# A change to a kernel

A Trainium2 kernel in raw Bass. Each change is traced through the code before it is run; then its result is given, and at the end why.

## The inputs

From the reference program:

~~~python
D_MODEL = 1024
BATCH = 1
SEQ = 256
DEPTH = 1
MEM_LEN = 256
BLOCK = 128
WINDOW = 128
EPS = 1e-6
DA_HEADS = 8
DA_HEAD_DIM = 64
DA_V_DIM = 2 * DA_HEAD_DIM
WA_HEADS = 16
WA_KV_HEADS = 4
WA_HEAD_DIM = 64
XA_HEADS = 4
XA_HEAD_DIM = 256
N_BRANCH = 3
DA_QK_W = DA_HEADS * 2 * DA_HEAD_DIM
DA_V_W = DA_HEADS * DA_V_DIM
WA_Q_W = WA_HEADS * WA_HEAD_DIM
WA_KV_W = WA_KV_HEADS * WA_HEAD_DIM
XA_W = XA_HEADS * XA_HEAD_DIM
GATE_W = N_BRANCH * D_MODEL
IN_WIDTHS = (DA_QK_W, DA_QK_W, DA_V_W, WA_Q_W, WA_KV_W, WA_KV_W, XA_W, GATE_W)
IN_W = sum(IN_WIDTHS)
N_EXPERTS = 16
EC_FACTOR = 2
D_EXPERT = 2048
LAMBDA_STD = 0.1
DEPTH_2 = 2
N_MIXERS = 2
HEAD_DIM = 64
N_HEADS = D_MODEL // HEAD_DIM
MIX_WIDTH = N_HEADS * HEAD_DIM
N_KV_A = max(1, N_HEADS // 8)
N_KV_B = max(1, N_HEADS // 4)
MOBA_BLOCK = 256
MOBA_TOPK = 3
MOBA_Q_CHUNK = 16
ROPE_THETA = 10000.0
NORM_EPS = 1e-5
NEG = -1e30
N_LAYERS_A = (DEPTH_2 + 1) // 2
N_LAYERS_B = DEPTH_2 // 2
DEPTH_3 = 2
D_FF = 2816
def setup_inputs(seed=0):
    out = dict(first_inputs(seed))
    for name, value in second_inputs(seed + 1).items():
        if name != "x":
            out[name + "_2"] = value
    for name, value in third_inputs(seed + 2).items():
        if name != "x":
            out[name + "_3"] = value
    return out
def setup_inputs(seed=0):
    import zlib
    import numpy as np
    out = dict(_drawn_inputs(seed))
    spreads = {}
    factors = {'mem_norm_g': 2.672, 'da_lambda_k2': 4.067}
    for name, (base, spread) in spreads.items():
        noise = np.random.default_rng([zlib.crc32(name.encode()), seed]).standard_normal(out[name].shape)
        drawn = base * np.exp(spread * noise) if base else spread * noise
        out[name] = __import__('jax').numpy.asarray(drawn.astype(out[name].dtype))
    for name, factor in factors.items():
        out[name] = (out[name] * factor).astype(out[name].dtype)
    return out
~~~

## The kernel

This version passes the check below. Parts that the changes do not touch are left out, as marked.

~~~python
from contextlib import ExitStack
import numpy as np
import concourse.bass as bass
from concourse import mybir
F32 = mybir.dt.float32
FR = mybir.dt.float32r
ALU = mybir.AluOpType
ACT = mybir.ActivationFunctionType
AX = mybir.AxisListType
P = 128
T = 256
D = 1024
# ... lines 13 to 23 left out
for _n, _c in (("attn_norm_g", 8), ("mem_norm_g", 8), ("ffn_norm_g", 8), ("final_norm_g", 8), ("norm_g_2", 16),
# ... lines 25 to 93 left out
class Count:
    def __init__(self, sem):
        self.sem, self.n, self.at, self.dry = sem, 0, {}, True
    def inc(self, *names):
# ... lines 98 to 100 left out
        return self.sem, 1
    def mark(self, name):
        assert self.at.setdefault(name, self.n) == self.n, name
    def val(self, name):
        return self, self.at.get(name, 0) if self.dry else self.at[name]
class Landed:
    def __init__(self, sem):
        self.sem, self.n = sem, 0
    def one(self):
        self.n += 16
        return self.sem, 16
class Met:
    def __init__(self):
        self.seen = {}
    def new(self, *marks):
        for count, v in marks:
            if v > self.seen.get(count, 0):
                self.seen[count] = v
                yield count.sem, v
# ... lines 120 to 129 left out
    def next(self):
        self.i += 1
        return self.ids[(self.i - 1) % len(self.ids)]
class Load:
    def __init__(self, parts, n=0):
        self.parts, self.n, self.slot, self.value, self.pair = parts, n, None, None, None
        self.before, self.pair_before = [], None
# ... lines 137 to 145 left out
def run(g):
    for _ in g:
        pass
# ... lines 149 to 165 left out
class Program:
    def __init__(self, nc, A, out, ctx):
        self.A, self.out = A, out
        def sb(name, cols):
            return ctx.enter_context(nc.sbuf_tensor(name, [P, cols], F32))
        def sem(name):
            return ctx.enter_context(nc.semaphore(name))
# ... lines 173 to 181 left out
        self.xw, self.ptw, self.tw = self.U_(41, 3), self.U_(44, 1), self.U_(45, 2)
        self.late = self.U_(40, 3)
        self.ps = ctx.enter_context(nc.psum_tensor("ps", [P, 8, 512], F32))
        self.pe, self.act = Count(sem("tensor_wrote")), Count(sem("scalar_wrote"))
        self.dve, self.pool = Count(sem("vector_wrote")), Count(sem("gpsimd_wrote"))
# ... lines 187 to 192 stand in the diff
        self.stored = sem("output_stored")
        self.WH, self.WL = [self.R_(u, 2) for u in (0, 4, 8, 12, 12, 18)], [self.R_(u, 2) for u in (2, 6, 10, 14, 16, 20)]
        self.XP = (self.R_(8, 2), self.R_(10, 2))
        sm = self.sm
        self.SINK, self.NSINK = sm[:, 0:32], sm[:, 288:320]
        self.LAM = sm[:, 32:288].rearrange("p (a b) -> p a b", a=4)
        self.LV = sm[:, 320:328]
        self.ST = sm[:, 384:512].rearrange("p (r c) -> p r c", r=4)
        self.RSTD, self.SM2 = sm[:, 512:768], sm[:, 768:1024]
        self.CB = self.cst[:, NFIRST:NFIRST + BIG]
# ... lines 203 to 209 stand in the diff
            i += 1
        assert u + n <= PARTS[i + 1]
        return tensors[i][:, (u - PARTS[i]) * U:(u + n - PARTS[i]) * U]
    def U_(self, u, n):
# ... lines 214 to 216 left out
    def B(self, i, n=1):
        return self.U_(12 + 2 * i, 2 * n)
# ... lines 219 to 224 left out
    def V(self, name, i=0):
        o = VEC[name][0] + i
        return self.vec[:, o:o + 1]
    def bank(self, name):
        return self.ps[:, self.where.get(name, 0), :]
    def plan(self):
        A = self.A
        self.loads, self.at = [], {}
        slots, rows = list(range(4)), lambda src: src.rearrange("(k p) n -> p k n", p=P)
        count, pairs, in_unit, in_pair, ring, landed = [0], [0], {}, {}, [0, 1], {}
        def add(parts, n=0):
            load, q = Load(parts, n), len(self.loads)
            load.slot = slots[count[0] % len(slots)]
            count[0] += 1
            unit, size = PLACES[load.slot]
            units = range(unit, unit + size, 2)
            load.before = sorted({in_unit[u] for u in units if u in in_unit})
            in_unit.update((u, q) for u in units)
            landed[load.slot] = landed.get(load.slot, 0) + 16 * len(parts)
            load.value = (self.landed[load.slot], landed[load.slot])
            if n:
                load.pair = ring[pairs[0] % len(ring)]
                pairs[0] += 1
                load.pair_before = in_pair.get(load.pair)
                in_pair[load.pair] = q
            self.loads.append(load)
# ... lines 251 to 277 left out
        columns("daq", W1, 0, 1024)
# ... lines 279 to 294 left out
        for x in range(16):
# ... lines 296 to 310 left out
            else:
                for j in range(2):
                    add([(lambda s: s, A["w_exp_down"][x, 8 * j * P:8 * (j + 1) * P, :].rearrange("(p r) n -> p (r n)", r=8))])
                continue
# ... lines 315 to 368 left out
    def slot_opens(self, slot):
        unit = PLACES[slot][0]
# ... lines 371 to 382 left out
    def base(self, q):
        return self.U_(*PLACES[self.loads[q].slot])
    def pair_w(self, q):
        load = self.loads[q]
        return self.WH[load.pair][:, 0:load.n], self.WL[load.pair][:, 0:load.n]
    def pair_free(self, q, h):
        before = self.loads[q].pair_before
        at = self.at
        stage = {at["ffn00.in"] + 2: "final2", at["ffn00.in"] + 3: "final2"}
        if q in (at["qa0"], at["k0"]):
            return [self.pe.val(("raw", self.expert_last[4 * self.loads[q].pair]))]
        if q in stage:
            return self.over(stage[q])
        if self.loads[q].pair == 5:
            return [self.pe.val(("used", self.x3_readers[q], 1))]
        if q == at["o0"]:
            return [self.dve.val(("final1", "o", 7))]
        if 0 <= q - at["rwkv.o"] < 4:
            return [[self.pe.val(("used", before, h))], [self.pe.val(("ps", "W2", 1, 1))], [self.pe.val("chunks"), self.pool.val("vb0")],
                    [self.pe.val("chunks")]][q - at["rwkv.o"]]
        if q in (at["sgu.out"] + 6, at["sgu.out"] + 7):
            return [self.pe.val(("ps", "mix", 7)), self.dve.val(("mix", 7))]
        return [self.pe.val(("used", before, h))] if before is not None else []
    def over(self, stage):
        return [c.val(("over", stage)) for c in (self.pe, self.act, self.dve, self.pool)]
    def end(self, count, stage):
        count.mark(("over", stage))
    def halves(self, name):
# ... lines 411 to 417 stand in the diff
                for w in S.new(self.dve.val("lam_sums")):
                    e.wait_ge(*w)
                e.dma_start(self.WR, A["w_router"].rearrange("(k p) n -> p k n", p=P)).then_inc(*self.router_in.one())
            for b in load.before:
                if self.loads[b].n:
                    for w in S.new(self.act.val(("hi", b, 1)), self.dve.val(("lo", b, 1))):
# ... lines 424 to 427 left out
            if not load.before and load.slot >= 4:
                for w in S.new(*self.slot_opens(load.slot)):
                    e.wait_ge(*w)
            if q == self.at["rwkv.o"] + 1:
                for w in S.new(self.pe.val(("ps", "Gt", 5, 1, 1))):
# ... lines 433 to 438 stand in the diff
            elif q == 3:
                e.dma_start(self.sm[:, 0:16], A["wa_sink"].partition_broadcast(P)).then_inc(*self.rest_in.one())
                e.dma_start(self.sm[:, 16:32], A["sinks_a_2"].partition_broadcast(P)).then_inc(*self.rest_in.one())
                for i, n in enumerate(("da_lambda_q1", "da_lambda_k1", "da_lambda_q2", "da_lambda_k2")):
                    e.dma_start(self.LAM[:, i, :], A[n].partition_broadcast(P)).then_inc(*self.rest_in.one())
                for c in (slice(NFIRST, TABLES.start), slice(TABLES.stop, NCONST)):
                    e.dma_start(self.cst[:, c], A["consts"][:, c]).then_inc(*self.rest_in.one())
            elif q == self.at["qb0"]:
                for w in S.new(self.pe.val(("ps", "moe15", 3))):
                    e.wait_ge(*w)
                e.dma_start(self.cst[:, TABLES], A["consts"][:, TABLES]).then_inc(*self.tables_in.one())
# ... lines 450 to 456 left out
    def a_ahead(self, e, q):
        for i in (q, q + 1):
            if i < self.a_next or i >= len(self.loads) or not self.loads[i].n:
                continue
            self.a_next = i + 1
            for h in range(2):
                self.a_hi(e, i, h)
# ... lines 464 to 470 stand in the diff
        for i in range(self.a_next - 1, q):
            self.a_ahead(e, i)
# ... lines 473 to 479 stand in the diff
    def v_upto(self, e, q):
        for i in range(self.v_next - 1, q):
            self.v_ahead(e, i)
    def v_ahead(self, e, q):
        for i in (q, q + 1):
            if i < self.v_next or i >= len(self.loads) or not self.loads[i].n:
                continue
# ... lines 487 to 536 left out
    def t_proj(self, e, name, n, x, ready, ring, freed, in_last=None):
        for c in range(n):
            yield from self.t_fm(e, name, c, self.at[name] + c, x, ready, ring, freed, in_last if c == n - 1 else None)
# ... lines 540 to 654 left out
    def v_bound(self, e, name, banks, old, scale, rows, rows_landed, pair, ahead=None):
# ... lines 656 to 668 left out
        def scaled(tt):
# ... lines 670 to 676 left out
            for f in range(2):
# ... lines 678 to 680 left out
                e.scalar_tensor_tensor(out=X[:, tt, c], in0=X[:, tt, c], scalar=mv[:, 0:1], in1=g[:, c], op0=ALU.subtract,
                                       op1=ALU.mult).then_inc(*dve.inc(n("gained", f)))
# ... lines 683 to 686 left out
                for w in self.Vw.new(dve.val(n("gained", f)), dve.val(n("rstd"))):
# ... lines 688 to 737 left out
    def a_copy_rows(self, dst):
        def evacuate(e, name, load):
            for c, tt, v in self.halves_of(load):
# ... lines 741 to 755 left out
    def by_dve(self, name):
        return lambda c: [(self.dve, ("out", name, c))]
    def t_rms(self, e, name, tmp, ring, fs=range(8), first=True, last=True):
        if first:
            self.rms_free = self.take(ring.next(), name, (self.act, (name, "sd")))
        for n, f in enumerate(fs):
            added = self.pool.val((name, "sum")) if f < 2 and name != "n1" else self.act.val((name, "sq", f // 2))
# ... lines 763 to 768 left out
    def g_sum(self, e, name, tmp, j, last=False):
        to, v = F(tmp)[:, 0:2, :], F(tmp)[:, 2 * j:2 * j + 2, :]
        for w in self.Gw.new(self.act.val((name, "sq", 0)), self.act.val((name, "sq", j)), *([self.pool.val((name, "sum", self.summed))] if self.summed else [])):
# ... lines 772 to 774 left out
    def a_square(self, e, name, src, tmp, j, ready):
        for w in self.Aw.new(*ready):
            e.wait_ge(*w)
        v = slice(2 * j, 2 * j + 2)
        e.activation(F(tmp)[:, v, :], F(src)[:, v, :], ACT.Square).then_inc(*self.act.inc((name, "sq", j)))
    def a_squares_of(self, name, src, tmp, ready=()):
        def evacuate(e, proj, c):
            if c:
                self.a_square(e, name, src, tmp, c - 1, [self.dve.val(("out", proj, c - 1)), *ready])
# ... lines 784 to 797 left out
    def v_normed(self, e, name, src, dst, gain, pair=None, dst_ready=()):
        for f in range(10):
            if f < 8:
                for w in self.Vw.new(self.dve.val((name, "rstd")), *dst_ready):
                    e.wait_ge(*w)
                e.scalar_tensor_tensor(out=F(dst)[:, f, :], in0=F(src)[:, f, :], scalar=self.V(*gain(f)), in1=self.RSTD,
# ... lines 804 to 811 left out
    def a_split(self, e, name, src, pair, ready, fs=range(8), scale=1.0):
# ... lines 813 to 816 left out
    def v_split(self, e, name, src, pair, fs=range(8), scale=1.0):
        for f in fs:
            for w in self.Vw.new(self.act.val((name, "h", f))):
                e.wait_ge(*w)
            hi, lo, s = f_(F(pair[0])[:, f, :]), F(pair[1])[:, f, :], F(src)[:, f, :]
            done = self.dve.inc((name, "l", f))
            if scale == 1.0:
                e.tensor_tensor(lo, s, hi, ALU.subtract).then_inc(*done)
            else:
                e.scalar_tensor_tensor(out=lo, in0=s, scalar=scale, in1=hi, op0=ALU.mult, op1=ALU.subtract).then_inc(*done)
    def t_to_tm(self, e, name, src, ring, ready, act_alone=False):
# ... lines 828 to 850 left out
    def t_to_fm(self, e, name, src, ring, ready, freed, js=range(4)):
# ... lines 852 to 1039 left out
    def mix_places(self):
        B, R = self.B, self.R
# ... lines 1042 to 1044 left out
        self.daq, self.dak, self.dav, self.waq, self.mk, self.mv, self.xaq = B(3), B(4), B(5), B(6), B(9), B(8), B(1)
        self.wak, self.wav = F(B(7)[:, 0:512], 2), tm(B(7)[:, 1024:1536])
        self.odt, self.merged = B(0), B(5)
        self.xg = both(self.pr(5, 6), F)
        self.op, self.xp2, self.mgp = self.pr(3, 4), self.pr(6, 0), (self.R_(18, 2), self.R_(44, 2))
        self.NLAM, self.SUBG = self.LV[:, 5:6], self.LV[:, 6:7]
# ... lines 1051 to 1060 stand in the diff
            e.wait_ge(*w)
        next(dak)
        self.t_rms(e, "mem", self.B(9), KB, (0, 1))
        run(dak)
        run(self.t_rows(e, "dav", H, self.halves("n1"), KB, self.rows_by(act, "dav")))
# ... lines 1066 to 1078 left out
        def dense_a():
            yield from self.t_proj(e, "mk", 4, mp, self.halves("mem"), DB, self.by_act("mk"))
            yield from self.t_rows(e, "mv", mp, self.halves("mem"), DB, self.rows_by(act, "mv"))
            yield from self.t_proj(e, "waq", 4, H, self.halves("n1"), DB, self.by_act("waq"))
            yield from self.t_proj(e, "wak", 1, H, self.halves("n1"), DB, self.by_act("wak"))
            yield from self.t_proj_tm(e, "wav", 256, H, self.halves("n1"), DB, self.by_act("wav"))
            yield from self.t_proj(e, "xaq", 4, H, self.halves("n1"), DB, self.by_act("xaq"))
        weave(self.t_attention(e, "da", 8, self.score_pair(lambda i: F(self.daq)[:, i, :], lambda i: F(self.dak)[:, i, :]),
                               1, da_values, da_scores), dense_a(), 26, 37)
        self.end(self.pe, "wa_in")
        def dense_b():
            yield from self.t_rows(e, "gate0", H, self.halves("n1"), DB, self.rows_by(act, "gate0"))
            for js in ((0, 1), (2, 3)):
                self.t_to_fm(e, "oda", tm(self.odt), DB, [self.dve.val("oda")],
                             lambda j: [(act, ("oda", "h", 2 * j)), (self.dve, ("oda", "l", 2 * j))], js)
                yield
            yield from self.t_rows(e, "da_o", both(self.op, F), self.halves("oda"), DB, self.rows_by(self.dve, "da_o"))
            yield from self.t_rows(e, "gate1", H, self.halves("n1"), DB, self.rows_by(act, "gate1"))
# ... lines 1097 to 1117 left out
        def dense_c():
            yield from self.t_rows(e, "gate2", H, self.halves("n1"), DB, self.rows_by(act, "gate2"))
            yield from self.t_rows(e, "wa_o", both(self.op, F), self.halves("wa"), DB, self.rows_by(self.dve, "wa_o"))
# ... lines 1121 to 1125 left out
        for n, step in enumerate(self.t_rows(e, "xa_o", both(self.xp2, F), self.halves("xa"), DB, self.rows_by(self.dve, "xa_o"))):
# ... lines 1127 to 1129 left out
        OUT = Ring(0, 1, 2, 3)
        self.t_fm_two(e, "out", self.at["out"], both(self.mgp, F), self.halves("merged"), OUT, self.by_dve("out"), lambda: merged(1))
        for c in range(2, 4):
            run(self.t_fm(e, "out", c, self.at["out"] + c, both(self.mgp, F), self.halves("merged"), OUT, self.by_dve("out"),
                          (lambda: self.t_rms(e, "ffn", self.CB, Ring(4), (0, 1), last=False)) if c == 3 else None))
# ... lines 1135 to 1149 stand in the diff
        self.a_upto(e, 1)
        daq, dak = self.a_proj(e, "daq", 4), self.a_proj(e, "dak", 4, self.a_copy(F(self.dak)))
        for step in range(7):
            next(daq)
            if step in (2, 4, 6):
                self.a_normed(e, "n1", self.B(8), self.XP, {2: (0, 1, 2), 4: (3, 4, 5), 6: (6, 7)}[step])
        for w in self.Aw.new(self.rest_all, self.dve.val("lam_sums")):
            e.wait_ge(*w)
        e.activation(self.LV[:, 2:4], self.LV[:, 0:2], ACT.Exp).then_inc(*act.inc("lam_exp"))
        for j in range(4):
            self.a_square(e, "mem", self.B(0), self.B(9), j, [self.pe.val(("ps", "n1"))])
        self.a_sqrt_table(e)
        run(daq)
        for c in range(4):
            next(dak)
            if c == 0:
                for w in self.Aw.new(self.dve.val(("out", "daq", 3))):
# ... lines 1167 to 1171 left out
        run(self.a_proj(e, "dav", 4, self.a_copy_rows(tm(self.dav))))
# ... lines 1173 to 1197 left out
        def gate(dst, ready=()):
            def evacuate(e, name, load):
                for c, tt, v in self.halves_of(load):
# ... lines 1201 to 1239 left out
        run(self.a_proj(e, "xa_o", 4))
# ... lines 1241 to 1243 left out
        merged_hi((2, 3))
        run(self.a_proj(e, "out", 4, self.a_squares_of("ffn", self.x, self.CB)))
        self.end(act, "mix")
    def v_mix(self, e):
# ... lines 1248 to 1267 stand in the diff
        def q_out(e, name, c):
            for w in self.Vw.new(self.pe.val(("ps", name, c)), dve.val(("n1", "rstd"))):
                e.wait_ge(*w)
            e.scalar_tensor_tensor(out=F(self.daq)[:, 2 * c:2 * c + 2, :], in0=it(self.bank((name, c))), scalar=0.125,
                                   in1=self.RSTD.unsqueeze(1).broadcast_to((P, 2, T)), op0=ALU.mult, op1=ALU.mult).then_inc(*dve.inc(("out", name, c)))
            for step in range(4 if c < 2 else 2 if c == 2 else 0):
                next(n1, None)
        daq, dak = self.v_proj(e, "daq", 4, q_out), self.v_proj(e, "dak", 4)
        for step in range(5):
            next(daq)
        for w in self.Vw.new(self.rest_all):
# ... lines 1279 to 1286 left out
        run(daq)
# ... lines 1288 to 1293 left out
        e.tensor_scalar(LV[:, 6:7], self.V("da_subln_g"), 1.0 - LAM_INIT, None, ALU.mult).then_inc(*dve.inc("subg"))
# ... lines 1295 to 1297 left out
        mem = self.v_normed(e, "mem", self.B(0), self.B(8), lambda f: ("mem_norm_g", f), self.pr(6, 7),
                            [self.act.val(("n1", "h", 7)), dve.val(("n1", "l", 7))])
# ... lines 1300 to 1305 left out
        run(mem)
        run(self.v_proj(e, "dav", 4))
# ... lines 1308 to 1330 left out
        def oda_split(js):
            for j in js:
                hi, lo = (F(v)[:, 2 * j:2 * j + 2, :] for v in self.op)
                for w in self.Vw.new(self.act.val(("oda", "h", 2 * j))):
                    e.wait_ge(*w)
                e.scalar_tensor_tensor(out=lo, in0=it(self.bank(("oda", j))), scalar=self.SUBG, in1=f_(hi), op0=ALU.mult,
                                       op1=ALU.subtract).then_inc(*dve.inc(("oda", "l", 2 * j), ("oda", "l", 2 * j + 1)))
        def branch(G, gate, add):
            def evacuate(e, name, load):
                for c, tt, v in self.halves_of(load):
# ... lines 1341 to 1345 left out
                for c, tt, v in self.halves_of(load) if add else ():
# ... lines 1347 to 1376 left out
        def merged_lo(js):
            for j in js:
                hi, lo = (F(v)[:, 2 * j:2 * j + 2, :] for v in self.mgp)
                for w in self.Vw.new(self.act.val(("merged", "h", 2 * j))):
                    e.wait_ge(*w)
                e.scalar_tensor_tensor(out=lo, in0=it(self.bank(("merged", j))), scalar=0.5, in1=f_(hi), op0=ALU.mult,
# ... lines 1383 to 1387 left out
        run(xa_o)
# ... lines 1389 to 1392 left out
        def gained(e, name, c):
            residual(e, name, c)
            for f in (2 * c, 2 * c + 1):
                for w in self.Vw.new(dve.val(("out", name, c))):
                    e.wait_ge(*w)
                e.tensor_scalar(F(self.h2)[:, f, :], F(self.x)[:, f, :], self.V("ffn_norm_g", f), None, ALU.mult).then_inc(*dve.inc(("ffn", "o", f)))
        run(self.v_proj(e, "out", 4, gained))
        self.end(dve, "mix")
    def v_residual(self, X):
        def evacuate(e, name, c):
            d = X[:, 2 * c:2 * c + 2, :]
            for w in self.Vw.new(self.pe.val(("ps", name, c))):
                e.wait_ge(*w)
# ... lines 1406 to 1412 stand in the diff
        for stage in ("da_in", "wa_in", "xa_in"):
            self.end(self.pool, stage)
        self.end(self.pool, "xo_in")
        self.end(self.pool, "merged")
        for j in range(1, 3):
# ... lines 1418 to 1420 left out
        B, SM2 = self.B, self.SM2
# ... lines 1422 to 1434 left out
    def t_moe(self, e):
# ... lines 1436 to 1440 left out
        for r in range(2):
            for j in range(4):
# ... lines 1443 to 1445 left out
                for w in self.Tw.new(*free, dve.val(("ffn", "o", k)), (self.router_in, 16)):
# ... lines 1447 to 1495 left out
        for x in range(16):
# ... lines 1497 to 1501 left out
            for i in range(8 // rows):
                for bb in (ba, bu):
                    for r in range(rows):
                        k = rows * i + r
                        for j in range(4):
                            for w in self.Tw.new(self.loads[q].value, dve.val(("xe", x // 4, 0)) if k < 4 else act.val(("xe", x // 4, 1)), *free):
                                e.wait_ge(*w)
                            t = e.matmul(ps[32 * j:32 * j + 32, bb, :], XE[:, k, c:c + 32], k_(self.base(q), rows)[:, r, 512 * j:512 * j + 512],
# ... lines 1510 to 1524 left out
            for i in range(4 if x in (0, 15) else 8):
                for w in self.Tw.new(*free, dve.val(("moe prod", x))):
                    e.wait_ge(*w)
                if x in (0, 15):
                    t = e.transpose(ps[:, b, i * P:(i + 1) * P], S1[:, i:i + 4 * P - 3:4], self.IDN)
                    continue
# ... lines 1531 to 1538 left out
            for j in range(loads):
                for r in range(rows):
                    for c in range(2):
                        o = 64 * c + 32 * (r % 2)
                        for w in self.Tw.new((self.row_in[r], 16) if q == self.tail else self.loads[q].value, dve.val(("prodT", x)), *free):
                            e.wait_ge(*w)
                        at = 32 * (loads * r + j)
                        t = e.matmul(ps[o:o + 32, b, :], self.AT_[x % 2][:, at:at + 32],
                                     k_(self.base(q), rows)[:, r, 512 * c:512 * c + 512], start=j == 0 and r < 2, stop=j == loads - 1 and r >= rows - 2)
# ... lines 1548 to 1562 left out
    def a_moe(self, e):
        pe, act = self.pe, self.act
        self.a_sqrt_table(e)
        self.a_square(e, "ffn", self.x, self.CB, 3, [self.dve.val(("out", "out", 3))])
# ... lines 1567 to 1699 left out
    def a_gained_hi(self, e, name, src, hi, gain, j, ready):
        for f in (2 * j, 2 * j + 1):
            for w in self.Aw.new(*ready):
                e.wait_ge(*w)
            e.activation(hi[:, f, :], F(src)[:, f, :], ACT.Copy, scale=gain(f)).then_inc(*self.act.inc((name, "h", f)))
    def v_gained_lo(self, e, name, src, lo, gain, j):
        hi = self.H3[0] if name == "final2" else self.H[0]
        for f in (2 * j, 2 * j + 1):
            for w in self.Vw.new(self.act.val((name, "h", f))):
                e.wait_ge(*w)
            e.scalar_tensor_tensor(out=lo[:, f, :], in0=F(src)[:, f, :], scalar=gain(f), in1=f_(hi[:, f, :]), op0=ALU.mult,
# ... lines 1711 to 1737 left out
    def t_second(self, e):
        DB, OB, RB = Ring(0, 1), Ring(6, 7), Ring(4, 5)
# ... lines 1740 to 1749 left out
        def first_chunk(name, q, ready):
            wp, b = both(self.pair_w(q), k_), DB.next()
# ... lines 1752 to 1761 left out
        for l in range(2):
            nkv, n = (2, 4)[l], "%d" % l
            kd, vt, norm = self.kd(nkv), self.vt(nkv), "norm2" + n
            ready, by_q = self.halves(norm), self.by_act("q" + n)
# ... lines 1766 to 1768 left out
            else:
                run(self.t_fm(e, "q" + n, 0, self.at["qa" + n], H, ready, DB, by_q,
                              lambda: self.t_rms(e, norm, self.B(9), Ring(7), (0, 1, 6, 7))))
            run(self.t_proj(e, "k" + n, 1, H, ready, DB, self.by_act("k" + n)))
            rope("q" + n, F(self.qb), 0, ("out", "q" + n, 0), [])
            run(self.t_fm(e, "q" + n, 1, self.at["qb" + n], H, ready, DB, by_q))
# ... lines 1775 to 1778 left out
            run(self.t_proj_tm(e, "v" + n, 64 * nkv, H, ready, DB, self.by_act("v" + n)))
# ... lines 1780 to 1783 left out
            def dense_z():
                yield from self.t_fm(e, "q" + n, 2, self.q_load(n, 2), H, ready, DB, by_q)
                yield
                yield from self.t_fm(e, "q" + n, 3, self.q_load(n, 3), H, ready, DB, by_q)
# ... lines 1788 to 1791 left out
                yield from self.t_proj(e, "z" + n, 4, H, ready, DB, lambda c: [(dve, ("scaled", "z" + n, c))])
# ... lines 1793 to 1798 left out
            run(self.t_proj(e, "o" + n, 4, both(self.zp, F), self.halves("gated" + n), Ring(0, 1, 3, 4), self.by_dve("o" + n)))
            self.end(self.pe, "layer" + n)
    def a_second(self, e):
        act, dve = self.act, self.dve
        for j in (0, 2, 1, 3):
            self.a_gained_hi(e, "norm20", self.x, self.H[0], lambda f: self.G20[:, f:f + 1], j, [dve.val(("out", "moe15", j)), act.val("w20")])
# ... lines 1805 to 1808 left out
        for j in range(4):
            self.a_square(e, "final1", self.x, self.B(0), j, [])
        for l in range(2):
# ... lines 1812 to 1862 left out
            after, hi = ("final2", self.H3[0]) if l else ("norm21", self.H[0])
            gain = (lambda f: self.V("final_g_2", f)) if l else (lambda f: self.V("norm_g_2", 8 + f))
            def gained(c):
                self.a_gained_hi(e, after, self.x2, hi, gain, c, [dve.val(("out", "o" + n, c))])
                self.a_square(e, after, self.x2, self.B(9), c, [])
            def chunk(e, name, c):
                if c:
                    gained(c - 1)
                if c == 3:
                    self.a_ahead(e, self.at["ffn00.in"] if l else self.at["qa1"])
            run(self.a_proj(e, "o" + n, 4, chunk))
            self.end(act, "layer" + n)
            gained(3)
            self.a_sqrt_table(e)
        self.end(act, "final2")
    def v_second(self, e):
# ... lines 1879 to 1892 left out
        for l in range(2):
# ... lines 1894 to 1899 left out
            for w in self.Vw.new(dve.val((norm, "rstd")), (self.tables_in, 16)):
# ... lines 1901 to 1918 left out
            def own_norm():
                if l == 0:
# ... lines 1921 to 1923 left out
                    for f in range(8):
                        for w in self.Vw.new(dve.val(("final1", "rstd"))):
                            e.wait_ge(*w)
                        e.scalar_tensor_tensor(out=F(self.x2)[:, f, :], in0=F(self.x)[:, f, :], scalar=self.V("final_norm_g", f), in1=self.SM2,
# ... lines 1928 to 1992 left out
            gain = (lambda f: self.V("final_g_2", f)) if l else (lambda f: self.V("norm_g_2", 8 + f))
            residual = self.v_residual(F(self.x2))
            def gained(c):
                self.v_gained_lo(e, after, self.x2, lo, gain, c)
                for f in (2 * c, 2 * c + 1) if l else ():
                    e.tensor_scalar(F(self.B(6))[:, f, :], F(self.x2)[:, f, :], gain(f), None, ALU.mult).then_inc(*dve.inc((after, "u", f)))
            def chunk(e, name, c):
                if c:
                    gained(c - 1)
# ... lines 2002 to 2004 left out
            run(self.v_proj(e, "o" + n, 4, chunk))
            self.end(dve, "layer" + n)
            gained(3)
        self.end(dve, "final2")
    def third_places(self):
        B, sm = self.B, self.sm
# ... lines 2011 to 2039 left out
    def a_ffn(self, e, name):
        act = self.act
        self.end(act, name + ".in")
        q, o, hi = self.at[name + ".in"], self.at[name + ".out"], F(self.ffn_pair[0], 22)
        def rounded(c):
            for w in self.Aw.new(self.pe.val(("ps", name, "t", c)), *self.over(name + ".in")):
                e.wait_ge(*w)
            e.activation(hi[:, 2 * c:2 * c + 2, :], it(self.bank((name, "t", c))), ACT.Copy).then_inc(*act.inc((name, "h", c)))
# ... lines 2048 to 2061 left out
    def v_ffn(self, e, name):
        dve = self.dve
        self.end(dve, name + ".in")
        q, o, hi, lo = self.at[name + ".in"], self.at[name + ".out"], F(self.ffn_pair[0], 22), F(self.ffn_pair[1], 22)
        def rest(c):
# ... lines 2067 to 2069 left out
            e.tensor_tensor(lo[:, v, :], it(self.bank((name, "t", c))), f_(hi[:, v, :]), ALU.subtract).then_inc(*dve.inc((name, "l", c)))
# ... lines 2071 to 2089 left out
    def t_third(self, e):
# ... lines 2091 to 2098 left out
        final2 = self.halves("final2")
# ... lines 2100 to 2157 left out
    def g_rest(self, e):
        A, pool = self.A, self.pool
# ... lines 2160 to 2164 left out
        def rows(u, i):
            e.dma_start(self.U_(u, 2), A["ln_rows"][i].partition_broadcast(P)).then_inc(*self.rows_in.one())
# ... lines 2167 to 2178 left out
        e.dma_start(self.U_(30, 2), A["b_in_v"].partition_broadcast(P)).then_inc(*self.side[0].one())
        rows(28, 0)
        past("ffn00.in", "sgu_in")
        e.dma_start(self.U_(26, 2), A["sgu_ln_g_3"].partition_broadcast(P)).then_inc(*self.side[0].one())
        e.dma_start(self.U_(28, 2), A["sgu_ln_b_3"].partition_broadcast(P)).then_inc(*self.side[0].one())
        rows(44, 1)
        past("sgu_v")
        e.dma_start(self.U_(8, 2), A["spT"]).then_inc(*self.side[1].one())
        e.dma_start(self.U_(10, 2), A["b_sp"].partition_broadcast(P)).then_inc(*self.side[1].one())
# ... lines 2188 to 2197 left out
        e.dma_start(self.late[:, 0:sum(CT[n] for n in LATE)], A["consts2"]).then_inc(*self.late_in.one())
# ... lines 2199 to 2238 left out
    def a_sgu(self, e):
# ... lines 2240 to 2250 left out
        def gelu(e, name, c):
            for i in range(2):
                for w in self.Aw.new(self.pe.val(("ps", name, c))):
                    e.wait_ge(*w)
                e.activation(self.u[:, 2 * c + i, :], it(self.bank((name, c)))[:, i, :], ACT.Gelu,
                             bias=self.V("sgu_b_in_3", 2 * c + i)).then_inc(*act.inc(*([("gelu_u", c)] if i else [])))
# ... lines 2257 to 2352 left out
        U_, B = self.U_, self.B
# ... lines 2354 to 2418 left out
    def t_rwkv(self, e):
# ... lines 2420 to 2435 left out
        for j in range(4):
            banks = [(b + 1 + 2 * j + n) % 8 for n in range(2)]
            free = [w for n in range(2) for w in self.take(banks[n], ("wa"[n], j), (act, ("wa"[n], j)))]
            for i in range(2):
                f = 2 * j + i
                for n in range(2):
                    for w in self.Tw.new(*free, act.val("z2"), self.loads[q2].value):
# ... lines 2443 to 2447 left out
        def by_head(name, weights, src, freed, ready, ring=FB):
# ... lines 2449 to 2456 left out
        gr = self.t_proj(e, "rwkv.r", 4, both(self.XP, F), self.halves("x0"), FB, self.by_act("rwkv.r"))
        next(gr)
        next(gr)
        by_head("ksq", sel, BV, (act, "knorm_sqrt"), [act.val("ksq"), (self.late_in, 16)])
# ... lines 2461 to 2470 left out
        run(gr)
        pe.mark("r_done")
        gw = k_(self.base(g1)[:, 0:1280])
        for name, c, n in (("z3", 0, P), ("z4", P, 32)):
            b = FB.next()
            free = self.take(b, name, (act, name))
            for k in range(8):
                for w in self.Tw.new(*free, dve.val(("x5", "o", 7)), self.loads[g1].value):
# ... lines 2479 to 2481 left out
        v_halves = self.t_proj_tm(e, "rwkv.v", 1024, both(self.XV, F), self.halves("x2"), Ring(7), self.by_act("rwkv.v"))
        next(v_halves)
        gv = self.base(g2)
        def gate(tt, banks):
            for c, b in banks:
                cc = slice(c * 512, c * 512 + 512)
                free = self.take(b, ("g", tt, c), (act, ("g", tt, c)))
                for w in self.Tw.new(*free, act.val("z4"), self.loads[g2].value):
# ... lines 2490 to 2547 left out
        for lev in range(1, 6):
# ... lines 2549 to 2560 left out
            elif lev == 4:
                run(v_halves)
# ... lines 2563 to 2653 left out
        ready, base = self.bound_ready("gated"), self.at["rwkv.o"]
        for tt in range(2):
# ... lines 2656 to 2664 left out
            for c in range(2):
                q = base + 2 * c
# ... lines 2667 to 2680 left out
    def a_rwkv(self, e):
# ... lines 2682 to 2685 left out
        def rounded(name, src, hi, ready):
            for f in range(8):
                for w in self.Aw.new(dve.val((name, "o", f)), *ready):
                    e.wait_ge(*w)
                e.activation(F(hi)[:, f, :], F(src)[:, f, :], ACT.Copy).then_inc(*act.inc((name, "h", f)))
# ... lines 2691 to 2694 left out
        def k_out(c):
            for i in range(2):
                for w in self.Aw.new(pe.val(("ps", "rwkv.k", c))):
                    e.wait_ge(*w)
                e.activation(F(KK)[:, 2 * c + i, :], self.bank(("rwkv.k", c))[:, i * T:(i + 1) * T], ACT.Copy,
                             scale=self.V("rwkv_k_k_3", 2 * c + i)).then_inc(*act.inc(("kk0", 2 * c + i)))
            out("rwkv.k", c, K_)
        def sigmoids(n, dst):
            for j in range(4):
                for i in range(2):
                    for w in self.Aw.new(pe.val(("ps", n, j))):
                        e.wait_ge(*w)
                    e.activation(F(dst)[:, 2 * j + i, :], self.bank((n, j))[:, i * T:(i + 1) * T], ACT.Sigmoid,
                                 bias=self.V("rwkv_%s0_3" % n, 2 * j + i)).then_inc(*act.inc(*([(n, j)] if i else [])))
# ... lines 2709 to 2739 left out
        for f in range(8):
# ... lines 2741 to 2743 left out
            e.activation(d, d, ACT.Copy, scale=self.V("rwkv_k_a_3", f)).then_inc(*act.inc(("ka", f)))
# ... lines 2745 to 2845 left out
    def v_rwkv(self, e):
# ... lines 2847 to 2858 left out
        def mixed(name, m, f, dst, ready):
            for w in self.Vw.new(dve.val(("shifted", f // 4)), *ready):
                e.wait_ge(*w)
            e.scalar_tensor_tensor(out=F(dst)[:, f, :], in0=XX[:, f, :], scalar=self.V("rwkv_mu_3", 8 * m + f), in1=X[:, f, :],
                                   op0=ALU.mult, op1=ALU.add).then_inc(*dve.inc((name, "o", f)))
        def rest(name, f, src, pair, ready=()):
# ... lines 2865 to 2891 left out
        for w in self.Vw.new((self.late_in, 16)):
# ... lines 2893 to 2962 left out
        masked("N", "ml0", self.T_, "N", [pe.val("r_done"), pe.val(("ps", "z4")), act.val(("hi", v0, 1)), dve.val(("lo", v0, 1))])
# ... lines 2964 to 3105 left out
    def g_rwkv(self, e):
        A, pe, act, dve, pool = self.A, self.pe, self.act, self.dve, self.pool
        m3 = lambda v: v.rearrange("p (a s) -> p a s", s=64)
        for w in self.Gw.new(pe.val("bv_free")):
            e.wait_ge(*w)
        e.dma_start(self.gg, A["rwkv_gn_g_3"].partition_broadcast(P)).then_inc(*self.side[1].one())
        e.dma_start(self.gb, A["rwkv_gn_b_3"].partition_broadcast(P)).then_inc(*self.side[1].one())
        VG, row = tm(self.rkk), lambda v: v.unsqueeze(1).broadcast_to((P, 2, 1024))
        each = lambda v: v.unsqueeze(2).broadcast_to((P, 32, 64))
        for w in self.Gw.new(pe.val(("ps", "bonus_rows")), dve.val("v_centred")):
            e.wait_ge(*w)
        e.tensor_tensor(m3(self.rkk), m3(self.VV), each(self.vmean), ALU.add).then_inc(*pool.inc("vb0"))
        for w in self.Gw.new(pool.val("vb0"), dve.val(("bonus", 1))):
            e.wait_ge(*w)
        e.tensor_tensor(m3(self.rkk), m3(self.rkk), each(self.bonus), ALU.mult).then_inc(*pool.inc("vb1"))
        for w in self.Gw.new(pool.val("vb1"), (self.side[1], 64)):
            e.wait_ge(*w)
        e.tensor_tensor(VG, VG, row(self.gb), ALU.add).then_inc(*pool.inc("vb"))
        for tt in range(2):
            v, g = VG[:, tt, :], tm(self.G_)[:, tt, :]
            for w in self.Gw.new(pool.val("vb"), act.val(("g", tt, 1))):
                e.wait_ge(*w)
            e.tensor_tensor(v, v, g, ALU.mult).then_inc(*pool.inc(("vg", tt)))
            for w in self.Gw.new(pool.val(("vg", tt))):
                e.wait_ge(*w)
            e.tensor_tensor(g, g, self.gg, ALU.mult).then_inc(*pool.inc(("gg", tt)))
# ... lines 3132 to 3138 stand in the diff
        self.summed = None
        self.bank_free = [()] * 8
        self.mix_places()
        self.third_places()
        self.sgu_places()
# ... lines 3144 to 3151 left out
    def scalar(self, e):
        A = self.A
        e.dma_start(self.vec[:, :], A["vecs"]).then_inc(*self.first_in.one())
        e.dma_start(self.cst[:, 0:NFIRST], A["consts"][:, 0:NFIRST]).then_inc(*self.first_in.one())
# ... lines 3156 to 3180 left out
def kernel(**inputs):
    import concourse.bacc as _bacc
    from concourse.bass_utils import run_bass_kernel_spmd as _run
    I = {n: np.asarray(a) for n, a in inputs.items()}
    nc = _bacc.Bacc("TRN2", target_bir_lowering=False, num_devices=1)
    arrays, A = {}, {}
# ... lines 3187 to 3189 left out
        A[name] = nc.dram_tensor("in_" + name, a.shape, mybir.dt.from_np(a.dtype), kind="ExternalInput").ap()
# ... lines 3191 to 3195 left out
        I[n] = np.concatenate([by_head(a[..., :1024], nkv, -1), a[..., 1024:z], by_head(a[..., z:], nkv, -1)], axis=-1)
# ... lines 3197 to 3199 left out
    give("xT", fmaj(I["x"]))
# ... lines 3201 to 3224 left out
~~~

## The check

Each version is built for the chip and then run in the instruction-level simulator with its race detector on. The run must end, and the outputs must be finite and agree with the reference within bounds. A version can fail by a data race, a semaphore race, a deadlock, NaN or inf, wrong values, a read of memory that it has not written, or a refusal by the build. The simulator fills memory that was never written with NaN and refuses most reads of bytes that still belong to an earlier tile. The race detector takes semaphore waits and drains, with what follows from them, as order. Queue order serves between TensorE's matmuls and transposes, except in the row-tile case below; on another engine it does not order a compute instruction's write after an earlier compute instruction's read, whatever the distance. It also counts as data races, when nothing orders them, two engines on one PSUM bank and 32-partition quadrant, reads included; two matmuls from different row tiles of one tiling mode into one bank and quadrant; and two Pool instructions in which different Q7 cores both read or both write the same 16 partitions, the cores being counted from each operand's start partition. A wait on an engine's compute instruction covers its earlier compute instructions. Most reads of SBUF or PSUM bytes last written under another tensor's name are refused, padding included.

## Change 1, to the kernel above

~~~diff
--- before.py
+++ after.py
@@ -187,6 +187,8 @@
         self.landed = [Landed(sem("slot%d_landed" % i)) for i in range(NSLOT)]
         self.first_in, self.rest_in = Landed(sem("first_inputs_landed")), Landed(sem("rest_inputs_landed"))
         self.side = Landed(sem("side_landed")), Landed(sem("side2_landed"))
+        self.x_half_in, self.x_rest_in = Landed(sem("first_half_of_x_landed")), Landed(sem("second_half_of_x_landed"))
+        self.w_half_in = Landed(sem("first_half_of_weights_landed"))
         self.router_in, self.tables_in = Landed(sem("router_landed")), Landed(sem("second_tables_landed"))
         self.late_in, self.rows_in = Landed(sem("late_landed")), Landed(sem("norm_rows_landed"))
         self.row_in = [Landed(sem("last_row%d_landed" % r)) for r in range(4)]
@@ -203,7 +205,8 @@
         self.IDN = self.C("ident")
         self.where = {}
         self.plan()
-        self.first_all, self.rest_all = (self.first_in, 48), (self.rest_in, 16 * 9)
+        self.tables_all, self.half_all = (self.first_in, 32), ((self.x_half_in, 16), (self.w_half_in, 16))
+        self.first_all, self.rest_all = (self.tables_all, (self.x_rest_in, 16)), (self.rest_in, 16 * 9)
     def units_of(self, tensors, u, n):
         i = 0
         while u >= PARTS[i + 1]:
@@ -411,7 +414,10 @@
         return lambda k: (self.act.val((name, "h", k)), self.dve.val((name, "l", k)))
     def sync(self, e):
         S, A = Met(), self.A
-        e.dma_start(self.B(2), A["xT"]).then_inc(*self.first_in.one())
+        e.dma_start(self.B(2)[:, 0:1024], A["xT"][:, 0:1024]).then_inc(*self.x_half_in.one())
+        (view, src), place = self.loads[0].parts[0], self.base(0)
+        e.dma_start(view(place)[:, 0:4, :], src[:, 0:4, :]).then_inc(*self.w_half_in.one())
+        e.dma_start(self.B(2)[:, 1024:2048], A["xT"][:, 1024:2048]).then_inc(*self.x_rest_in.one())
         for q in self.order:
             load = self.loads[q]
             if q == self.at["out"]:
@@ -433,6 +439,9 @@
                     e.wait_ge(*w)
             base = self.base(q)
             for r, (view, src) in enumerate(load.parts):
+                if q == 0:
+                    e.dma_start(view(base)[:, 4:8, :], src[:, 4:8, :]).then_inc(*self.landed[load.slot].one())
+                    continue
                 e.dma_start(view(base), src).then_inc(*(self.row_in[r] if q == self.tail else self.landed[load.slot]).one())
             if q == 1:
                 e.dma_start(self.B(0), A["memT"]).then_inc(*self.rest_in.one())
@@ -464,7 +473,7 @@
     def a_hi(self, e, i, h):
         load, step = self.loads[i], self.loads[i].n // 2
         c = slice(h * step, h * step + step)
-        for w in self.Aw.new(load.value, *self.pair_free(i, h)):
+        for w in self.Aw.new(self.half_all[1] if i == 0 and h == 0 else load.value, *self.pair_free(i, h)):
             e.wait_ge(*w)
         e.activation(self.WH[load.pair][:, c], self.base(i)[:, c], ACT.Copy).then_inc(*self.act.inc(("hi", i, h)))
     def a_upto(self, e, q):
@@ -473,7 +482,7 @@
     def v_lo(self, e, i, h):
         load, step = self.loads[i], self.loads[i].n // 2
         c = slice(h * step, h * step + step)
-        for w in self.Vw.new(load.value, self.act.val(("hi", i, h))):
+        for w in self.Vw.new(self.half_all[1] if i == 0 and h == 0 else load.value, self.act.val(("hi", i, h))):
             e.wait_ge(*w)
         e.tensor_tensor(self.WL[load.pair][:, c], self.base(i)[:, c], f_(self.WH[load.pair][:, c]),
                         ALU.subtract).then_inc(*self.dve.inc(("lo", i, h)))
@@ -1051,10 +1060,13 @@
     def t_mix(self, e):
         DB, KB, OB = Ring(0, 1), Ring(2, 3, 4, 5, 6, 7, 0, 1), Ring(6, 7)
         H, mp, act = self.H, self.mp, self.act
-        for w in self.Tw.new(self.first_all):
+        daq = self.t_proj(e, "daq", 4, self.xg, self.halves("xg"), DB, self.by_dve("daq"))
+        next(daq)
+        next(daq)
+        for w in self.Tw.new(*self.first_all):
             e.wait_ge(*w)
         self.t_rms(e, "n1", self.B(9), KB)
-        run(self.t_proj(e, "daq", 4, self.xg, self.halves("xg"), DB, self.by_dve("daq")))
+        run(daq)
         dak = self.t_proj(e, "dak", 4, H, self.halves("n1"), KB, self.by_act("dak"))
         next(dak)
         for w in self.Tw.new(self.rest_all):
@@ -1135,15 +1147,16 @@
         self.end(self.pe, "mix")
     def a_mix(self, e):
         act = self.act
-        for j in range(4):
-            self.a_square(e, "n1", self.x, self.B(9), j, [self.first_all])
-        gained = lambda j: self.a_gained_hi(e, "xg", self.x, self.xg[0], lambda f: self.V("attn_norm_g", f), j, [])
+        gained = lambda j: self.a_gained_hi(e, "xg", self.x, self.xg[0], lambda f: self.V("attn_norm_g", f), j,
+                                            [self.tables_all, self.half_all[0]] if j < 2 else self.first_all)
         gained(0)
         self.a_hi(e, 0, 0)
         gained(1)
+        gained(2)
         self.a_hi(e, 0, 1)
-        gained(2)
         gained(3)
+        for j in range(4):
+            self.a_square(e, "n1", self.x, self.B(9), j, self.first_all)
         self.a_sqrt_table(e)
         self.a_sd(e, "n1", 1e-6)
         self.a_next = 1
@@ -1248,20 +1261,18 @@
         dve, LV, LAM = self.dve, self.LV, self.LAM
         for eps, column in self.EPS.items():
             e.memset(column, eps).then_inc(*dve.inc(*(["eps"] if eps == 64e-5 else [])))
-        for w in self.Vw.new(self.first_all):
-            e.wait_ge(*w)
         def gained_lo(j):
             for f in (2 * j, 2 * j + 1):
-                for w in self.Vw.new(self.act.val(("xg", "h", f))):
+                for w in self.Vw.new(*([self.tables_all, self.half_all[0]] if j < 2 else self.first_all), self.act.val(("xg", "h", f))):
                     e.wait_ge(*w)
                 e.scalar_tensor_tensor(out=self.xg[1][:, f, :], in0=F(self.x)[:, f, :], scalar=self.V("attn_norm_g", f), in1=f_(self.xg[0][:, f, :]),
                                        op0=ALU.mult, op1=ALU.subtract).then_inc(*dve.inc(("xg", "l", f)))
         gained_lo(0)
         self.v_lo(e, 0, 0)
         gained_lo(1)
+        gained_lo(2)
         self.v_lo(e, 0, 1)
         self.v_next = 1
-        gained_lo(2)
         gained_lo(3)
         self.v_rstd(e, "n1")
         n1 = self.v_normed(e, "n1", self.x, self.B(8), lambda f: ("attn_norm_g", f), self.XP)
@@ -1406,7 +1417,7 @@
             e.tensor_tensor(d, it(self.bank((name, c))), d, ALU.add).then_inc(*self.dve.inc(("out", name, c)))
         return evacuate
     def g_mix(self, e):
-        for w in self.Gw.new(self.first_all):
+        for w in self.Gw.new(*self.first_all):
             e.wait_ge(*w)
         for j in range(1, 4):
             self.g_sum(e, "mem", self.B(9), j, j == 3)
@@ -3132,7 +3143,7 @@
     def begin(self, dry):
         for count in (self.pe, self.act, self.dve, self.pool):
             count.n, count.dry = 0, dry
-        for landed in (*self.landed, *self.row_in, *self.side, self.first_in, self.rest_in, self.late_in, self.rows_in, self.router_in, self.tables_in):
+        for landed in (*self.landed, *self.row_in, *self.side, self.first_in, self.rest_in, self.late_in, self.rows_in, self.router_in, self.tables_in, self.x_half_in, self.x_rest_in, self.w_half_in):
             landed.n = 0
         self.Tw, self.Aw, self.Vw, self.Gw = Met(), Met(), Met(), Met()
         self.a_next = self.v_next = 0
~~~

### Trace

1. The hunks in order.
- Init: adds `x_half_in`, `x_rest_in` and `w_half_in`.
- `tables_all` is `(first_in, 32)`. `half_all` holds two pairs, and `first_all` becomes a tuple of two pairs.
- `sync`: the xT load into B(2) is split at column 1024. Rows k 0..3 of load 0 are issued between the halves.
- `sync` loop: for q == 0 only k 4..7 are loaded, on the slot semaphore.
- `a_hi`, `v_lo`: (0, 0) waits on `w_half_in`.
- `t_mix`: two `next(daq)` come ahead of the `first_all` wait and of `t_rms("n1")`. Banks are DB = 0, 1 and KB starting at 2.
- `a_mix`: the squares into B(9) move behind `gained(3)`, and `gained(2)` moves ahead of `a_hi(0, 1)`.
- `v_mix`: the blanket wait goes, and `gained_lo(2)` moves ahead of `v_lo(0, 1)`.
- `g_mix`: the tuple is starred. `begin`: three counters are added to the reset.

2. Form of the marks. `Met.new` runs `for count, v in marks`, so a nested tuple would break it. The uses of `first_all` are `self.Tw.new(*self.first_all)`, `self.Gw.new(*self.first_all)`, the `ready` argument of `a_square` (which does `new(*ready)`), the same in `a_gained_hi`, and the starred conditional in `gained_lo`. Each yields pairs. `half_all[1]` is passed whole as one pair `(w_half_in, 16)`. Every printed use has the right form.

3. Totals. `first_in` now receives vecs 16 and consts 16 from `scalar`, total 32, and the wait is 32. The Trainium skill's DMA page warns that only a full count proves landing when DMAs share a semaphore; 32 is the full count. `x_half_in`, `x_rest_in` and `w_half_in` each have one DMA and a wait of 16. `rest_in`: memT 1, sinks 2, lambdas 4, consts 2, which is 9, against `16 * 9`. Slot 0: `plan` adds `16 * len(parts)`; with one part that is 16, and the loop still posts one increment per part for q == 0. The first half is counted elsewhere, so `load.value` stays exact. No count is off.

4. Do the weight halves match the column halves? `a_hi` with h = 0 reads columns 0 to step, where step = n // 2. A daq load has 1024/4 = 256 output columns by 8 k-tiles, so n = 2048 and step = 1024. `rows` gives `p k n`, and `view(place)[:, 0:4, :]` in k-major order covers 4 * 256 = 1024 columns. `columns` itself is left out, but `pair_w` read through `k_` in `first_chunk` shows the k-major layout. Split (0, 0) reads only what `w_half_in` guards. Split (0, 1) reads 1024 to 2047, guarded by `load.value`. Match.

5. Do the x halves match? `F(self.x)[:, f, :]` covers columns 256f to 256f+255. `gained(0)` and `gained(1)` use f 0..3, columns 0 to 1023, and wait on `tables_all` and `half_all[0]`. `gained(2)` and `gained(3)` use f 4..7 and wait on `first_all`. The gain `self.V(...)` reads vec, landed under `tables_all`.

6. `first_all` no longer contains `x_half_in`, and a DMA issued earlier need not complete earlier. Does anyone read the first half of x with only `first_all`? The ACT squares j = 0, 1 read f 0..3 under `first_all`, but `gained(0)` waited on `x_half_in` earlier on ACT. DVE waits on it in `gained_lo(0)`. `t_rms("n1")` on PE reads ACT's squares in B(9) behind `self.act.val((name, "sq", f // 2))`. Pool's `g_sum("mem")` reads B(9) behind `act.val((name, "sq", ...))` and does not touch x. Closed.

7. The removed DVE wait also covered vec and consts for later DVE work. `gained_lo(0)` waits on `tables_all` before its first read of vec, and `gained_lo(2)` takes `x_rest_in` before `v_rstd` and `v_normed`. The EPS memsets in front never stood behind the wait.

8. Slot 0 reuse. The next load in slot 0 waits on `("hi", 0, 1)` and `("lo", 0, 1)`. ACT's count for (0, 1) covers (0, 0), which ran after `w_half_in >= 16`, and DVE is alike. The overwriting DMA is therefore ordered after both half DMAs and all their readers. The early DMA at the head of `sync` writes slot 0 with nothing before it: `load.before` is empty for q = 0, and slot 0 is below 4, so no opening wait was skipped.

9. Could the new PE order deadlock? PE now runs two steps of daq before `t_rms("n1")`. ACT's splits of load 1 come at `self.a_upto(e, 1)`, behind `self.a_sd(e, "n1", 1e-6)`, which needs the n1 sums of PE. If two steps of `t_proj` reached chunk 1, PE would wait on DVE's `("lo", 1, 0)`, which needs ACT's `("hi", 1, 0)`, while ACT waited on PE. So: how many steps does a chunk take?

10. The body of `t_fm` is left out. Printed evidence: `dense_a` passes 4 + 4 + 4 + 1 + 1 + 4 = 18 loads and is woven with a length of 37, near 2 * 18 and far from 18. On ACT, `range(7)` steps of a four-chunk `a_proj` do not exhaust it. `a_hi` and `pair_free` work per half h, and `("used", q, h)` is marked per half. Two steps per chunk fits all of these, so two `next` calls issue chunk 0's two halves and stop before chunk 1. The cycle does not form on this reading; the exact yield place stays unseen.

11. Trip for chunk 0. First half: PE needs xg h and l for 0..3 and hi/lo (0, 0). ACT order: gained(0), hi(0,0), gained(1), gained(2), hi(0,1), gained(3). DVE order: lo for gained 0, lo(0,0), gained 1, gained 2, lo(0,1), gained 3. Each DVE step waits on an ACT step that comes in the same sequence, and none waits on PE: `pair_free(0, h)` has no `before` and returns []. Second half: xg 4..7 and hi/lo (0, 1), all supplied without PE. Then the squares need only `first_all`, PE sums n1, ACT takes the root, and DVE the reciprocal. PE's remaining chunks follow: chunk 1 in bank 1, and chunk 2 in bank 0 after `("out", "daq", 0)`, whose DVE step needs `("n1", "rstd")`, which needs the n1 sums already issued. No cycle.

12. PSUM. Chunk 0 is in bank 0 and n1 in KB's first bank, 2. ACT reads bank 2 while PE writes 0 or 1, so no bank is shared. `bank_free` starts empty, so the early `take` waits on nothing. KB returns to 0 and 1 only after six more takes, later in program order than daq.

13. Does PE's chunk 0 read anything that the moved `first_all` wait protected? It reads xg and WH/WL, made by ACT and DVE. The constants for the sums come in `t_rms`, still behind the wait.

14. Squares into B(9) moved later: their reader `t_rms("n1")` waits on their marks, and the mem squares overwrite B(9) only after `self.pe.val(("ps", "n1"))`. `a_next` and `v_next` are still set to 1 after both splits of load 0, so nothing is split twice. The dry pass recomputes the counts for the new order.

15. Operands: the two x DMAs and the two weight DMAs slice a free dimension and keep all 128 partitions. The new instruction order adds no engine or memory pairing.

16. Weighing. No fault was found. The riskiest new access is PE's early daq steps before the n1 sums, a deadlock if they reached chunk 1; the two-steps-per-chunk count, borne out by the 37 of `weave`, closes it apart from the unseen yields. Next is the first half of x under `first_all`, closed by `half_all[0]` in `gained(0)` and `gained_lo(0)`. The forecast is that the version passes, with the small remainder on deadlock.

Verdict before the run: it passes the check (chance of passing: 88 in 100).

### Result

The version passed the check. It also gave the right result on a Trainium2 chip.

## Why change 1 passed

A near version failed with a semaphore race:

~~~text
SemaphoreRace: Activation (I-13943) waits for semaphore $122 first_inputs_landed >= 32, which can be met by Activation (I-13940) (incremented it to 16), Activation (I-13941) (incremented it to 32) and also by Activation (I-13941) (incremented it to 32), SP (I-19899) (incremented it to 48): on hardware the wait may pass after either.
~~~

From that version to this one (the hunks that bear on the fault; 3 others are left out):

~~~diff
--- before.py
+++ after.py
@@ -188,5 +188,6 @@
         self.first_in, self.rest_in = Landed(sem("first_inputs_landed")), Landed(sem("rest_inputs_landed"))
         self.side = Landed(sem("side_landed")), Landed(sem("side2_landed"))
-        self.x_half_in, self.w_half_in = Landed(sem("first_half_of_x_landed")), Landed(sem("first_half_of_weights_landed"))
+        self.x_half_in, self.x_rest_in = Landed(sem("first_half_of_x_landed")), Landed(sem("second_half_of_x_landed"))
+        self.w_half_in = Landed(sem("first_half_of_weights_landed"))
         self.router_in, self.tables_in = Landed(sem("router_landed")), Landed(sem("second_tables_landed"))
         self.late_in, self.rows_in = Landed(sem("late_landed")), Landed(sem("norm_rows_landed"))
@@ -205,6 +206,6 @@
         self.where = {}
         self.plan()
-        self.first_all, self.rest_all = (self.first_in, 48), (self.rest_in, 16 * 9)
         self.tables_all, self.half_all = (self.first_in, 32), ((self.x_half_in, 16), (self.w_half_in, 16))
+        self.first_all, self.rest_all = (self.tables_all, (self.x_rest_in, 16)), (self.rest_in, 16 * 9)
     def units_of(self, tensors, u, n):
         i = 0
@@ -417,5 +418,5 @@
         (view, src), place = self.loads[0].parts[0], self.base(0)
         e.dma_start(view(place)[:, 0:4, :], src[:, 0:4, :]).then_inc(*self.w_half_in.one())
-        e.dma_start(self.B(2)[:, 1024:2048], A["xT"][:, 1024:2048]).then_inc(*self.first_in.one())
+        e.dma_start(self.B(2)[:, 1024:2048], A["xT"][:, 1024:2048]).then_inc(*self.x_rest_in.one())
         for q in self.order:
             load = self.loads[q]
@@ -1148,5 +1149,5 @@
         act = self.act
         gained = lambda j: self.a_gained_hi(e, "xg", self.x, self.xg[0], lambda f: self.V("attn_norm_g", f), j,
-                                            [self.tables_all, self.half_all[0]] if j < 2 else [self.first_all])
+                                            [self.tables_all, self.half_all[0]] if j < 2 else self.first_all)
         gained(0)
         self.a_hi(e, 0, 0)
@@ -1263,5 +1264,5 @@
         def gained_lo(j):
             for f in (2 * j, 2 * j + 1):
-                for w in self.Vw.new(*([self.tables_all, self.half_all[0]] if j < 2 else [self.first_all]), self.act.val(("xg", "h", f))):
+                for w in self.Vw.new(*([self.tables_all, self.half_all[0]] if j < 2 else self.first_all), self.act.val(("xg", "h", f))):
                     e.wait_ge(*w)
                 e.scalar_tensor_tensor(out=self.xg[1][:, f, :], in0=F(self.x)[:, f, :], scalar=self.V("attn_norm_g", f), in1=f_(self.xg[0][:, f, :]),
@@ -1417,5 +1418,5 @@
         return evacuate
     def g_mix(self, e):
-        for w in self.Gw.new(self.first_all):
+        for w in self.Gw.new(*self.first_all):
             e.wait_ge(*w)
         for j in range(1, 4):
~~~

The easiest place to break is the wait for the tables alone. `scalar` posts two increments on `first_in`, for `vecs` and for the first columns of `consts`, and `tables_all` waits for 32. That wait identifies its DMAs only if every other increment of the semaphore is ordered after the wait or after the two increments that it counts. The line that keeps it so is `e.dma_start(self.B(2)[:, 1024:2048], A["xT"][:, 1024:2048]).then_inc(*self.x_rest_in.one())`, with `first_all` made of `self.tables_all` and `(self.x_rest_in, 16)`.

The near version put that SP DMA on `first_in`, for a total of 48, while still waiting for 32. Its message lists the two Activation DMAs, and also the second of them with SP's, as ways to meet `first_inputs_landed >= 32`. The wait could then pass with one table not landed. The rule is in the message, and the Trainium skill's DMA page supports it: engine completions of several DMAs in flight add up on a shared semaphore, so an intermediate value does not tell which bytes have landed.

The kernel before the change also shared `first_in` among three DMAs, but its printed waits used `first_all` at 48, the full total, which only all three can meet. Here 32 is again the full total, and each half of x and the early weight half has its own semaphore at 16.

The trace in hindsight. The forecast was right. Step 3 decided it: `first_in` gets 32 and the wait is for 32, a full count, with 16 of 16 on each new semaphore. Steps 6 and 8 close the first half of x and the reuse of slot 0. Step 12 is false in "only after six more takes": KB is `Ring(2, 3, 4, 5, 6, 7, 0, 1)`, and if n1 takes bank 2, five takes (3 to 7) lie between it and bank 0; order is unaffected. Step 16 ranks the early daq steps as riskiest, while the near run broke on the table wait that step 3 had checked. Steps 4, 9, 10 and 11 rest partly on the left-out bodies of `columns` and `t_fm`; the passing run settles the doubt about a deadlock.

To carry over. When a load is split so that work can start on part of the inputs, check that each wait for a part equals the full total of its semaphore, or that every increment it does not count is ordered after the wait or after those it counts, or give the later DMAs a semaphore of their own.
